# A change to a kernel

A Trainium2 kernel in raw Bass. Each change is traced through the code before it is run; then its result is given, and at the end why.

## The inputs

From the reference program:

~~~python
D_MODEL = 1024
BATCH = 1
SEQ = 256
DEPTH = 2
N_MIXERS = 2
N_A_LAYERS = (DEPTH + 1) // 2
N_B_LAYERS = DEPTH // 2
N_HEADS = 16
HEAD_DIM = 64
N_KV_HEADS = 4
GROUP = N_HEADS // N_KV_HEADS
IDX_HEADS = 8
IDX_DIM = 64
TOPK_MAX = 256
Q_BLOCK = 128
Q_W = N_HEADS * HEAD_DIM
KV_W = N_KV_HEADS * HEAD_DIM
IQ_W = IDX_HEADS * IDX_DIM
DSA_WIDTHS = (Q_W, KV_W, KV_W, IQ_W, IDX_DIM, IDX_HEADS)
DSA_IN = sum(DSA_WIDTHS)
DSA_SPLITS = tuple(int(s) for s in np.cumsum(DSA_WIDTHS)[:-1])
RWKV_HEAD = 64
RWKV_HEADS = D_MODEL // RWKV_HEAD
DECAY_LORA = 64
AAA_LORA = 64
GATE_LORA = 160
GN_EPS = 64e-5
D_FF = 2816
N_MOD = 9
RMS_EPS = 1e-6
kernel_name = "hybrid_dsa_rwkv7_macaron_adaln"
~~~

The reference program's inputs, by name, type and shape:

~~~text
x: float32 [1, 256, 1024]
c: float32 [1, 1024]
ada_w: float32 [2, 1024, 9216]
ada_b: float32 [2, 9216]
ffn_w_gu: float32 [2, 2, 1024, 5632]
ffn_w_down: float32 [2, 2, 2816, 1024]
dsa_w_in: float32 [1, 1024, 2120]
dsa_q_norm: float32 [1, 64]
dsa_k_norm: float32 [1, 64]
dsa_ik_norm: float32 [1, 64]
dsa_w_out: float32 [1, 1024, 1024]
rwkv_mu: float32 [1, 6, 1024]
rwkv_w_rkv: float32 [1, 3, 1024, 1024]
rwkv_w0: float32 [1, 1024]
rwkv_w1: float32 [1, 1024, 64]
rwkv_w2: float32 [1, 64, 1024]
rwkv_a0: float32 [1, 1024]
rwkv_a1: float32 [1, 1024, 64]
rwkv_a2: float32 [1, 64, 1024]
rwkv_g1: float32 [1, 1024, 160]
rwkv_g2: float32 [1, 160, 1024]
rwkv_k_k: float32 [1, 1024]
rwkv_k_a: float32 [1, 1024]
rwkv_r_k: float32 [1, 16, 64]
rwkv_ln_w: float32 [1, 1024]
rwkv_ln_b: float32 [1, 1024]
rwkv_w_out: float32 [1, 1024, 1024]
~~~

## The kernel

This version passes the check below. Parts that the changes do not touch are left out, as marked.

~~~python
from contextlib import ExitStack
import concourse.bass as bass
from concourse import mybir
P = 128
F32 = mybir.dt.float32
F32R = mybir.dt.float32r
BF16 = mybir.dt.bfloat16
ALU = mybir.AluOpType
ACT = mybir.ActivationFunctionType
AX = mybir.AxisListType
RMS_EPS = 1e-6
def trunk(nc, a, out):
    SEQ, D = a["x"].shape[1:]
    TT = SEQ // P
    KD = D // P
    FF = a["ffn_w_down"].shape[2]
    FB = 256
    NB = FF // FB
    HD = 64
    QH = a["dsa_w_out"].shape[1] // HD
    KVH = 4
    IH = 8
    TOPK = min(256, SEQ // 4)
    DSA_SMALL = HD + IH
    CH = 32
    NC = SEQ // CH
    RH = a["rwkv_r_k"].shape[1]
    WA, GL = a["rwkv_w1"].shape[2], a["rwkv_g1"].shape[2]
    DECAY = 0.6065306597126334
    GN_EPS = 64e-5
    NEG = -3.0e38
    TAKEN = -3.4e38
    HIDDEN = -1.0e30
    HALF = 512
    NMOD = a["ada_w"].shape[2] // D
    HV = NMOD * D // HALF
    assert TT == 2 and KD == 8 and FF == NB * FB and NB == 11
    FFN_BLOCK0 = (0, 18, 29, 48)
    ADA_FRONT = 5
    ADA_FFN = ((5, NB), (18, NB), (29, 7), (36, 0))
    ctx = ExitStack()
    with ctx:
        ctx.enter_context(nc.allow_non_contiguous_dma(reason="columns of small vectors"))
        def sb(name, shape, dt=F32):
            return ctx.enter_context(nc.sbuf_tensor(name, shape, dt))
        def sem(name):
            return ctx.enter_context(nc.semaphore(name))
        top = {"at": -(-nc.sbuf_base // 64) * 64}
        def place(name, shape, dt=F32, at=None):
            size = 1
            for n in shape[1:]:
                size *= n
            size *= 2 if dt == BF16 else 4
            start = top["at"] if at is None else at
            t = nc.alloc_sbuf_tensor_at(name, shape, dt, offset=start)
            if at is None:
                top["at"] = -(-(start + size) // 32) * 32
            return t
# ... lines 59 to 63 left out
        mods = place("mods", [P, HV, HALF])
# ... lines 65 to 69 left out
        ones = place("ones", [P, P])
        ccol = place("ccol", [P, KD])
        cact = place("cact", [P, KD])
        stat = place("stat", [P, 16])
# ... lines 74 to 95 left out
        ada_acc = place("ada_acc", [P, HALF])
# ... lines 97 to 126 left out
        AR = place("AR", [P, KD, TT, 2, P], at=gu_at)
# ... lines 128 to 130 left out
        U = place("U", [P, TT, D], at=gu_at + 56 * K1)
        WT = place("WT", [P, KD, SEQ], at=xT_at)
# ... lines 133 to 145 left out
        S = place("S", [P, KD, HD], at=r0 + 16384)
# ... lines 147 to 156 left out
        bank = [ctx.enter_context(nc.psum_tensor(f"bank{i}", [P, HALF], F32)) for i in range(8)]
        acc = [[bank[0], bank[1]], [bank[2], bank[3]]]
        G = [bank[4], bank[5]]
        TB = [bank[6], bank[7]]
# ... lines 161 to 167 left out
        ada_in = [sem(f"ada_in_{i}") for i in range(4)]
        bias_in = sem("bias_in")
        ada_step = sem("ada_step")
        ada_sum = sem("ada_sum")
        mods_ready = sem("mods_ready")
# ... lines 173 to 175 left out
        t_ready = [sem("t_ready_0"), sem("t_ready_1")]
        hT_hi_ready = [sem("hT_hi_0"), sem("hT_hi_1")]
        hT_ready = [sem("hT_ready_0"), sem("hT_ready_1")]
# ... lines 179 to 184 left out
        rstd_var = sem("rstd_var")
# ... lines 186 to 232 left out
        DSA_IN = [(2048, DSA_SMALL, lambda t: z_small[:, t, :]), (0, HALF, lambda t: z[:, t, 0:HALF]),
                  (HALF, HALF, lambda t: z[:, t, HALF:2 * HALF]), (2 * HALF, HALF, lambda t: z[:, t, 2 * HALF:3 * HALF]),
                  (3 * HALF, HALF, lambda t: z[:, t, 3 * HALF:4 * HALF])]
        GROUPS = [(0, "ik", None, 0), (1, "iq", 0, 0), (2, "iq", 1, 0), (3, "q", 0, 0), (6, "q", 0, 4), (7, "k", 0, 0),
                  (0, "k", 1, 0), (1, "q", 1, 0), (2, "q", 1, 4)]
        SCORES = [(4, 0, (0, 2, 4, 6)), (5, 0, (1, 3, 5, 7)), (3, 1, (0, 2)), (6, 1, (4, 6)), (7, 1, (1, 3)), (0, 1, (5, 7))]
        V0 = 2 * HALF + KVH * HD
        V_BLOCK, R_BLOCK, K_BLOCK, RWKV_OUT0 = 40, 42, 44, 46
        inv_dram = [nc.dram_tensor(f"inverse_{i}", [TT * 4 * RH, CH * CH], F32, kind="Internal").ap() for i in range(2)]
        g_ready_rwkv = sem("g_ready_rwkv")
        def blocks_of(f):
            n = ADA_FFN[f][1]
            if n in (0, NB):
                return [(0, 3, False), (3, 6, True), (9, 2, False)]
            return [(0, 3, False), (3, 4, True), (7, 4, False)]
        def run_blocks(eng, f, step):
            for first, count, loop in blocks_of(f):
                nv = ADA_FFN[f][1]
                if not loop:
                    for b in range(first, first + count):
                        step(b, b % 2, b < nv)
                else:
                    with eng.Fori(first, first + count - 1, 2) as b:
                        step(b, first % 2, first < nv)
                        step(b + 1, (first + 1) % 2, first < nv)
        block = ctx.enter_context(nc.Block())
        @block.sync
        def _(sp):
            x = a["x"].rearrange("b (t p) d -> p (b t) d", p=P)
            sp.dma_start(ccol[:], a["c"].rearrange("b (k p) -> p (b k)", p=P)).then_inc(c_in, 16)
            sp.dma_start(h[:], x).then_inc(h_in, 16)
            def slot_free(n, i, first):
                if not first:
                    sp.wait_ge(split[i], n)
            def load_block(n, i, left, right, first=False):
                slot_free(n, i, first)
                dst = raw[:, i, :].rearrange("p (k g c) -> p k g c", k=4, g=2)
                sp.dma_start(dst[:, :, 0, :], left).then_inc(raw_in[i], 16)
                sp.dma_start(dst[:, :, 1, :], right).then_inc(raw_in[i], 16)
            def load_mixer_block(n, w, cols):
                width = cols.stop - cols.start
                for i in range(2):
                    slot_free(n, i, False)
                    dst = raw[:, i, 0:4 * width].rearrange("p (k c) -> p k c", k=4)
                    src = w.rearrange("(k p) c -> p k c", p=P)
                    for j in range(2):
                        sp.dma_start(dst[:, 2 * j:2 * j + 2, :], src[:, 4 * i + 2 * j:4 * i + 2 * j + 2, cols]
                                     ).then_inc(raw_in[i], 16)
            def dsa():
                for i, name in enumerate(("dsa_q_norm", "dsa_k_norm", "dsa_ik_norm")):
                    for e in range(2):
                        sp.dma_start(head_gain[e * HD:(e + 1) * HD, i:i + 1], a[name].rearrange("l c -> c l")
                                     ).then_inc(gains_in, 16)
                for i, (c0, width, _) in enumerate(DSA_IN):
                    load_mixer_block(DSA_BLOCK0 + i, a["dsa_w_in"][0], slice(c0, c0 + width))
                for i in range(2):
                    load_mixer_block(DSA_OUT0 + i, a["dsa_w_out"][0], slice(i * HALF, (i + 1) * HALF))
            def ffn(f):
                layer, j = divmod(f, 2)
                n0 = FFN_BLOCK0[f]
                def gate_up(b, n):
                    for i in range(2):
                        rows = ffn_gu[layer, j, :, 4 * i:4 * i + 4, :, bass.ds(b * FB, FB)]
                        load_block(n, i, rows[:, :, 0, :], rows[:, :, 1, :], isinstance(n, int) and n == 0)
                def step(b, odd, ada):
                    if isinstance(b, int) and b == 0:
                        gate_up(0, n0)
                    if not (isinstance(b, int) and b == NB - 1):
                        gate_up(b + 1, n0 + b + 1)
                    slot_free(f * NB + b, 2, isinstance(b, int) and f * NB + b == 0)
                    sp.dma_start(raw[:, 2, :].rearrange("p (t d) -> p t d", t=2),
                                 ffn_dn[layer, j, :, bass.ds(b * 2, 2), :]).then_inc(raw_in[2], 16)
                run_blocks(sp, f, step)
            def rwkv(q):
# ... lines 307 to 312 left out
                sp.dma_start(cols[:, 4, :], r_k).then_inc(rwkv_in, 16)
                sp.wait_ge(ada_step, 36 * KD)
                for name, dst in (("rwkv_w1", w1), ("rwkv_a1", a1), ("rwkv_g1", g1)):
                    sp.dma_start(dst[:], a[name][0].rearrange("(k p) n -> p k n", p=P)).then_inc(lora1_in, 16)
                load_mixer_block(V_BLOCK, a["rwkv_w_rkv"][0, 2], slice(0, HALF))
                sp.wait_ge(uT_ready, 4)
# ... lines 319 to 328 left out
                def dram_block(i, t, c):
                    rows = slice((4 * t + c) * RH, (4 * t + c + 1) * RH)
                    return inv_dram[i][rows, :].rearrange("h (s u) -> s h u", s=CH)
                def sbuf_block(t, c):
                    return inv[c * CH:(c + 1) * CH, t, :, c * CH:(c + 1) * CH]
# ... lines 334 to 357 left out
        def _(pool):
            nc.gpsimd.memset(ident[:], 0.0).then_inc(consts, 1)
            nc.gpsimd.memset(ones[:], 1.0).then_inc(consts, 1)
            nc.gpsimd.memset(ada_bias[:], 0.0).then_inc(consts, 1)
            pool.wait_ge(consts, 3)
            nc.gpsimd.affine_select(out=ident[:], in_=ident[:], compare_op=ALU.not_equal, fill=1.0, base=0,
                                    pattern=[[-1, P]], channel_multiplier=1).then_inc(consts, 1)
            def causal(made, counts, buf, fill, masked):
                for t in range(TT):
                    pool.wait_ge(made, counts[t])
                    own = buf[:, t, t * P:(t + 1) * P]
                    nc.gpsimd.affine_select(out=own, in_=own, compare_op=ALU.is_ge, fill=fill, base=0,
                                            pattern=[[-1, P]], channel_multiplier=1).then_inc(masked, 1)
            nc.gpsimd.memset(masks[:], 1.0).then_inc(masks_made, 1)
            nc.gpsimd.memset(block_ones[:], 1.0).then_inc(masks_made, 1)
            made = {"masks": 2}
            def select(view, base, pattern, multiplier):
                pool.wait_ge(masks_made, made["masks"])
                nc.gpsimd.affine_select(out=view, in_=view, compare_op=ALU.is_ge, fill=0.0, base=base, pattern=pattern,
                                        channel_multiplier=multiplier).then_inc(masks_made, 1)
                made["masks"] += 1
            for i in range(2):
                view = masks[:, i, :].rearrange("p (c u) -> p c u", u=CH)
                select(view, 0, [[-CH, 4], [0, CH]], 1)
                select(view, CH - 1, [[CH, 4], [0, CH]], -1)
                select(view, i - 1, [[CH, 4], [1, CH]], -1)
            view = block_ones[:].rearrange("p (e c) -> p e c", e=2)
            select(view, 0, [[-HD, 2], [0, HD]], 1)
            select(view, HD - 1, [[HD, 2], [0, HD]], -1)
            causal(relu_used, (2, 6), score, NEG, score_masked)
            causal(offset_ready, (1, 2), offset, HIDDEN, offset_masked)
        @block.tensor
        def _(pe):
            def ada_total(v, spread):
                pe.wait_ge(ada_step, v * KD + KD)
                nc.tensor.matmul(spread[:], ones[:], ada_acc[:], start=True, stop=True).then_inc(ada_sum, 1)
            def turn_x(q):
                for i in range(4):
                    pe.wait_ge(xn_ready, 4 * q + i + 1)
                    for k in range(4):
                        mm = nc.tensor.transpose(bank[4 + i][:, k * P:(k + 1) * P], xn[:, i % 2, k * P:(k + 1) * P],
                                                 ident[:])
                    mm.then_inc(xn_turned, 1)
            def products(out_ap, sta_hi, sta_lo, mov_hi, mov_lo, start, stop):
                nc.tensor.matmul(out_ap, sta_hi, mov_hi, start=start, stop=False, skip_group_check=True)
                nc.tensor.matmul(out_ap, sta_hi, mov_lo, start=False, stop=False, skip_group_check=True)
                return nc.tensor.matmul(out_ap, sta_lo, mov_hi, start=False, stop=stop, skip_group_check=True)
            def gate_up(n, par, half, width=HALF):
                tok = slice(half * P, (half + 1) * P)
                for k in range(KD):
                    if half == 0 and k % 4 == 0:
                        pe.wait_ge(split[k // 4], n + 1)
                    mm = products(G[half][:, 0:width], xT_hi[:, k, tok], xT_lo[:, k, tok],
                                  gu_hi[:, par, k, 0:width], gu_lo[:, par, k, 0:width], k == 0, k == KD - 1)
                mm.then_inc(g_ready[half], 1)
            def turn_hidden(ub, half, first=False):
                pe.wait_ge(hid_ready[half], ub + 1)
                if not first:
                    pe.wait_ge(hT_ready[half], ub)
                for t in range(2):
                    mm = nc.tensor.transpose(TB[half][:, t * P:(t + 1) * P], hid[:, half, t * P:(t + 1) * P], ident[:])
                mm.then_inc(t_ready[half], 1)
            def down(ub, half, start, stop):
                pe.wait_ge(hT_ready[half], ub + 1)
                if half == 0:
                    pe.wait_ge(split[2], ub + 1)
                for t in range(2):
                    for d in range(2):
                        cols = slice(d * HALF, (d + 1) * HALF)
                        mm = products(acc[half][d][:], hT_hi[:, half, t, :], hT_lo[:, half, t, :],
                                      dn_hi[:, t, cols], dn_lo[:, t, cols], start and t == 0, stop and t == 1)
                mm.then_inc(d_done[half], 1)
            def ffn(f, q):
                turn_x(q)
                pe.wait_ge(xT_ready, 4 * (q if q < 4 else q - 1) + 4)
                n0 = FFN_BLOCK0[f]
                v0, nv = ADA_FFN[f]
                def step(b, odd, ada):
                    ub, par = f * NB + b, (n0 + odd) % 2
                    peeled = isinstance(b, int)
                    if not (peeled and b == 0):
                        pe.wait_ge(hid_ready[0], ub)
                    gate_up(n0 + b, par, 0)
                    if not (peeled and b == 0):
                        turn_ada(b)
                        turn_hidden(ub - 1, 1, peeled and ub == 1)
                        down(ub - 1, 0, peeled and b == 1, False)
                        pe.wait_ge(hid_ready[1], ub)
                    gate_up(n0 + b, par, 1)
                    turn_hidden(ub, 0, peeled and ub == 0)
                    if not (peeled and b == 0):
                        down(ub - 1, 1, peeled and b == 1, False)
                    if ada:
                        if not (peeled and b == 0):
                            pe.wait_ge(hT_ready[1], ub)
                        ada_total(v0 + b, TB[1])
                def turn_ada(b):
                    if nv and not (isinstance(b, int) and b > nv):
                        pe.wait_ge(mods_ready, v0 + b)
                run_blocks(pe, f, step)
                last = f * NB + NB - 1
                turn_ada(NB)
                turn_hidden(last, 1)
                down(last, 0, False, True)
                down(last, 1, False, True)
            def dsa(q):
                turn_x(q)
                pe.wait_ge(xT_ready, 4 * q + 4)
                for i, (_, width, _) in enumerate(DSA_IN):
                    n = DSA_BLOCK0 + i
                    for half in range(TT):
                        if i:
                            pe.wait_ge(z_out[half], i)
                        gate_up(n, n % 2, half, width)
                    if i in (1, 2):
                        ada_total(15 + i, TB[i % 2])
                def turn_group(g):
                    b, what, t, first = GROUPS[g]
                    if what == "ik":
                        pe.wait_ge(small_normed, 1)
                        tiles = [ik_twice[:, t2].rearrange("p a c -> p (a c)") for t2 in range(TT)]
                    elif what == "k":
                        pe.wait_ge(k_normed, t + 1)
                        tiles = [k_twice[:, g2].rearrange("p a c -> p (a c)") for g2 in range(KVH)]
                    else:
                        if what == "q":
                            pe.wait_ge(q_normed, t + 1)
                        else:
                            pe.wait_ge(z_out[t], 5)
                        c0 = 0 if what == "q" else 3 * HALF
                        tiles = [z[:, t, c0 + (first + j) * P:c0 + (first + j + 1) * P] for j in range(4)]
                    if b >= 6:
                        pe.wait_ge(mods_ready, 18)
                    if g >= 6:
                        pe.wait_ge(group_out, g - 5)
                    for j, tile in enumerate(tiles):
                        mm = nc.tensor.transpose(bank[b][:, j * P:(j + 1) * P], tile, ident[:])
                    mm.then_inc(group_turned, 1)
# ... lines 496 to 498 left out
                for b, t, heads in SCORES:
                    keys = (t + 1) * P
                    pe.wait_ge(z_out[b - 4 if b in (4, 5) else 0], 5)
                    for j, hh in enumerate(heads):
                        rows = slice(hh % 2 * HD, hh % 2 * HD + HD)
# ... lines 504 to 535 left out
            def attend(hh):
                j, e = divmod(hh, 2)
                pe.wait_ge(probsT_ready, hh + 1)
                if e == 0 and j >= 2:
                    pe.wait_ge(oT_out, j - 1)
                v0 = V0 + hh // (QH // KVH) * HD
                out_rows = bank[6 + j % 2][e * HD:(e + 1) * HD, :]
                nc.tensor.matmul(out_rows[:, 0:SEQ], z[:, 0, v0:v0 + HD], probsT[:, hh % 2, 0:SEQ],
                                 start=True, stop=False, skip_group_check=True)
                nc.tensor.matmul(out_rows[:, P:SEQ], z[:, 1, v0:v0 + HD], probsT[:, hh % 2, SEQ:SEQ + P],
                                 start=False, stop=True, skip_group_check=True).then_inc(o_ready, 1)
# ... lines 547 to 650 left out
                def by_head(t, sta, mov, banks, sem_out):
                    for hh in range(RH):
                        mm = nc.tensor.matmul(banks[hh // 8][:, hh % 8 * HD:(hh % 8 + 1) * HD], sta(hh), mov(hh),
                                              start=True, stop=True)
                        if hh % 8 == 7:
                            mm.then_inc(sem_out, 1)
# ... lines 657 to 731 left out
            for v in range(ADA_FRONT):
                if v >= 2:
                    pe.wait_ge(mods_ready, v - 1)
                ada_total(v, TB[v % 2])
            ffn(0, 0)
# ... lines 737 to 742 left out
        def _(act):
            def load_ada(v, layer, hv, first=False):
                if not first:
                    act.wait_ge(ada_step, v * KD - KD + 1)
                act.dma_start(ada_bias[0:1, :], a["ada_b"][layer:layer + 1, bass.ds(hv * HALF, HALF)]
                              ).then_inc(bias_in, 16)
                for i in range(4):
                    if not first:
                        act.wait_ge(ada_step, v * KD + 2 * i - 6)
                    act.dma_start(ada_raw[:, i], ada_w[layer, :, 2 * i:2 * i + 2, bass.ds(hv * HALF, HALF)]
                                  ).then_inc(ada_in[i], 16)
            def copy_mods(v, hv, spread):
                act.wait_ge(ada_sum, v + 1)
                nc.scalar.copy(mods[:, bass.ds(hv, 1), :].rearrange("p a n -> p (a n)"), spread[:]).then_inc(mods_ready, 1)
            def round_block(n, par, first=False, width=HALF):
                if not first:
                    act.wait_ge(g_ready[1], n - 1)
                for i in range(2):
                    act.wait_ge(raw_in[i], 32 * n + 32)
                    nc.scalar.copy(gu_hi[:, par, 4 * i:4 * i + 4, 0:width],
                                   raw[:, i, 0:4 * width].rearrange("p (k c) -> p k c", k=4)).then_inc(hi_ready[i], 1)
            def round_down(ub, first):
                if not first:
                    act.wait_ge(d_done[1], ub)
                act.wait_ge(raw_in[2], 16 * ub + 16)
                nc.scalar.copy(dn_hi[:], raw[:, 2, :].rearrange("p (t d) -> p t d", t=2)
                               ).then_inc(hi_ready[2], 1)
            def silu(n, ub, half, first=False):
                act.wait_ge(g_ready[half], n + 1)
                if not first:
                    act.wait_ge(t_ready[half], ub)
                nc.scalar.activation(hid[:, half, :], G[half][:, 0:FB], ACT.Silu).then_inc(silu_done[half], 1)
            def round_hidden(ub, half, first=False):
                act.wait_ge(t_ready[half], ub + 1)
                if not first:
                    act.wait_ge(d_done[half], ub)
                nc.scalar.copy(hT_hi[:, half], TB[half][:, 0:2 * P].rearrange("p (t c) -> p t c", t=2)
                               ).then_inc(hT_hi_ready[half], 1)
            def modulate(q, plain=False):
                act.wait_ge(h_in, 16)
                if q:
                    act.wait_ge(h_ready, 4 * q)
                for t in range(TT):
                    if t:
                        act.wait_ge(square_sum, TT * q + t)
                    nc.scalar.activation(junk[:], h[:, t, :], ACT.Square,
                                         accum_out=stat[:, t:t + 1]).then_inc(square_sum, 1)
                act.wait_ge(rstd_var, q + 1)
                nc.scalar.activation(stat[:, 4:6], stat[:, 2:4], ACT.Sqrt).then_inc(root, 1)
                for i in range(4):
                    act.wait_ge(xn_turned, 4 * q + i + 1)
                    if plain:
                        nc.scalar.copy(uT[:, 4 * (i % 2):4 * (i % 2) + 4, (i // 2) * P:(i // 2 + 1) * P],
                                       bank[4 + i][:].rearrange("p (k c) -> p k c", k=4)).then_inc(uT_ready, 1)
                        continue
                    nc.scalar.copy(xT_hi[:, 4 * (i % 2):4 * (i % 2) + 4, (i // 2) * P:(i // 2 + 1) * P],
                                   bank[4 + i][:].rearrange("p (k c) -> p k c", k=4)).then_inc(xT_hi_ready, 1)
            def dsa(q):
                def round_in(i):
                    n = DSA_BLOCK0 + i
                    round_block(n, n % 2, width=DSA_IN[i][1] if i < len(DSA_IN) else HALF)
                round_in(0)
                load_ada(16, 0, 16)
                modulate(q)
                round_in(1)
                for i, (_, width, dst) in enumerate(DSA_IN):
                    for half in range(TT):
                        act.wait_ge(g_ready[half], DSA_BLOCK0 + i + 1)
                        nc.scalar.copy(dst(half), G[half][:, 0:width]).then_inc(z_out[half], 1)
                    round_in(i + 2)
                    if i in (1, 2):
                        copy_mods(15 + i, 15 + i, TB[i % 2])
                    if i == 0:
                        load_ada(17, 0, 17)
                    else:
                        roots = {1: (0, 2), 2: (16, 16 + 2 * QH), 3: (4, 4 + 2 * KVH)}.get(i)
                        if roots:
                            r = dstat[:, roots[0]:roots[1]]
                            act.wait_ge(mean_ready, i)
                            nc.scalar.activation(r, r, ACT.Sqrt).then_inc(mean_root, 1)
                act.wait_ge(gains_in, 6 * 16)
                for g, (b, what, t, first) in enumerate(GROUPS):
                    act.wait_ge(group_turned, g + 1)
                    gain = {"q": 0, "k": 1, "ik": 2, "iq": None}[what]
                    src = bank[b][:].rearrange("p (j c) -> p j c", j=4)
                    if what == "ik":
                        dst, src = ikT[:], bank[b][:, 0:SEQ]
                    elif what == "q":
                        dst = qT[:, first:first + 4, t * P:(t + 1) * P]
                    else:
                        dst = (kT if what == "k" else iqT)[:, :, t * P:(t + 1) * P]
                    if gain is None:
                        nc.scalar.copy(dst, src).then_inc(group_out, 1)
                    else:
                        nc.scalar.activation(dst, src, ACT.Copy, scale=head_gain[:, gain:gain + 1]).then_inc(group_out, 1)
                for i, (b, _, _) in enumerate(SCORES):
                    act.wait_ge(scores_ready, i + 1)
                    act.wait_ge(k_normed, TT)
                    if i >= 2:
                        act.wait_ge(relu_used, i - 1)
                    nc.scalar.activation(relu[:, i % 2, :], bank[b][:], ACT.Relu).then_inc(relu_ready, 1)
                for i in range(2 * QH + 1):
                    if i < 2 * QH:
                        t = i % 2
                        act.wait_ge(max_ready, i + 1)
                        nc.scalar.activation(probs[:, i % 4, 0:(t + 1) * P], probs[:, i % 4, 0:(t + 1) * P], ACT.Exp,
                                             bias=dstat[:, 8 + i % 4:9 + i % 4],
                                             accum_out=dstat[:, 12 + i % 4:13 + i % 4]).then_inc(exp_ready, 1)
                    if i >= 4 and i % 2 == 0:
                        turned_probs(i // 2 - 2)
                for hh in range(QH - 1, QH):
                    turned_probs(hh)
                act.wait_ge(oT_out, QH // 2)
                for i in range(2):
                    ks = slice(4 * i, 4 * i + 4)
                    nc.scalar.copy(xT_hi[:, ks, :], oT[i]).then_inc(oT_hi_ready, 1)
            def turned_probs(hh):
                act.wait_ge(probs_turned, 2 * hh + 2)
                if hh >= 2:
                    act.wait_ge(o_ready, hh - 1)
                nc.scalar.copy(probsT[:, hh % 2, :], bank[4 + hh % 2][:, 0:3 * P]).then_inc(probsT_ready, 1)
            def rwkv(q):
                def r_in(n):
                    round_block(n, n % 2)
# ... lines 867 to 882 left out
                def round_mix(i):
                    act.wait_ge(mix_ready, 4 + i)
                    if i:
                        act.wait_ge(g_ready[1], V_BLOCK + 2 * i)
                    else:
                        act.wait_ge(lora_ready, 4)
                    for half in range(2):
                        ks = slice(4 * half, 4 * half + 4)
                        nc.scalar.copy(xT_hi[:, ks, :], mix[2][:, ks, :]).then_inc(mix_hi_ready, 1)
# ... lines 892 to 924 left out
                for i in range(12):
                    what, t, d = i // 4, i // 2 % 2, i % 2
                    act.wait_ge(tok_turned, i + 1)
                    nc.scalar.copy(tok[:, what, t, d * HALF:(d + 1) * HALF], bank[5 + i % 3][:]).then_inc(tok_out, 1)
                for t in range(TT):
                    for d in range(2):
                        act.wait_ge(x1_ready, 2 * t + d + 1)
                        nc.scalar.copy(U[:, t, d * HALF:(d + 1) * HALF], bank[6 + d][:]).then_inc(x1_out, 1)
                    for d in range(2):
                        act.wait_ge(u0_ready, 2 * t + d + 1)
                        nc.scalar.copy(U0[:, t, d * HALF:(d + 1) * HALF], bank[6 + d][:]).then_inc(u0_out, 1)
                    for d in range(2):
                        act.wait_ge(wt_ready, 2 * t + d + 1)
# ... lines 938 to 957 left out
            def ffn(f, q=None):
                if q is not None:
                    round_block(FFN_BLOCK0[f], FFN_BLOCK0[f] % 2)
                    modulate(q)
                n0 = FFN_BLOCK0[f]
                v0, nv = ADA_FFN[f]
                def step(b, odd, ada):
                    ub, n = f * NB + b, n0 + b
                    peeled = isinstance(b, int)
                    if not (peeled and b == 0):
                        silu(n - 1, ub - 1, 1, peeled and ub == 1)
                        round_hidden(ub - 1, 0, peeled and ub == 1)
                        round_down(ub - 1, peeled and ub == 1)
                        if nv and not (peeled and b > nv):
                            copy_mods(v0 + b - 1, v0 % HV + b - 1, TB[1])
                    if ada:
                        load_ada(v0 + b, v0 // HV, v0 % HV + b)
                    if not (peeled and b == NB - 1):
                        round_block(n + 1, (n0 + odd + 1) % 2, peeled and n == 0)
                    silu(n, ub, 0, peeled and ub == 0)
                    if not (peeled and b == 0):
                        round_hidden(ub - 1, 1, peeled and ub == 1)
                run_blocks(act, f, step)
                last = f * NB + NB - 1
                silu(n0 + NB - 1, last, 1)
                round_hidden(last, 0)
                round_down(last, False)
                if nv == NB:
                    copy_mods(v0 + NB - 1, v0 % HV + NB - 1, TB[1])
                round_hidden(last, 1)
            act.wait_ge(c_in, 16)
            nc.scalar.activation(cact[:], ccol[:], ACT.Silu).then_inc(c_ready, 1)
            act.wait_ge(consts, 4)
            for v in range(ADA_FRONT):
                load_ada(v, 0, v, v == 0)
                if v:
                    copy_mods(v - 1, v - 1, TB[(v - 1) % 2])
                else:
                    round_block(0, 0, True)
            copy_mods(ADA_FRONT - 1, ADA_FRONT - 1, TB[(ADA_FRONT - 1) % 2])
            modulate(0)
            ffn(0)
            dsa(1)
            ffn(1, 2)
            ffn(2, 3)
            rwkv(4)
            ffn(3, 5)
        @block.vector
        def _(dve):
            count = {"step": 0, "root": 0}
            def chain(ins):
                count["step"] += 1
                ins.then_inc(dve_step, 1)
                dve.wait_ge(dve_step, count["step"])
            def ada_products(v, first=False):
                dve.wait_ge(bias_in, 16 * v + 16)
                if not first:
                    dve.wait_ge(ada_sum, v)
                for k in range(KD):
                    if k % 2 == 0:
                        dve.wait_ge(ada_in[k // 2], 16 * v + 16)
                    if k:
                        dve.wait_ge(ada_step, v * KD + k)
                    nc.vector.scalar_tensor_tensor(out=ada_acc[:], in0=ada_raw[:, k // 2, k % 2, :],
                                                   scalar=cact[:, k:k + 1], in1=ada_acc[:] if k else ada_bias[:],
                                                   op0=ALU.mult, op1=ALU.add).then_inc(ada_step, 1)
            def rest_of_block(n, par, width=HALF):
                for i in range(2):
                    ks = slice(4 * i, 4 * i + 4)
                    dve.wait_ge(hi_ready[i], n + 1)
                    nc.vector.tensor_tensor(gu_lo[:, par, ks, 0:width],
                                            raw[:, i, 0:4 * width].rearrange("p (k c) -> p k c", k=4),
                                            gu_hi[:, par, ks, 0:width].bitcast(F32), ALU.subtract).then_inc(split[i], 1)
            def rest_of_down(ub):
                dve.wait_ge(hi_ready[2], ub + 1)
                nc.vector.tensor_tensor(dn_lo[:], raw[:, 2, :].rearrange("p (t d) -> p t d", t=2),
                                        dn_hi[:].bitcast(F32), ALU.subtract).then_inc(split[2], 1)
            def times_up(ub, half):
                dve.wait_ge(silu_done[half], ub + 1)
                nc.vector.tensor_tensor(hid[:, half, :], hid[:, half, :], G[half][:, FB:2 * FB], ALU.mult
                                        ).then_inc(hid_ready[half], 1)
            def rest_of_hidden(ub, half):
                dve.wait_ge(hT_hi_ready[half], ub + 1)
                nc.vector.tensor_tensor(hT_lo[:, half], TB[half][:, 0:2 * P].rearrange("p (t c) -> p t c", t=2),
                                        hT_hi[:, half].bitcast(F32), ALU.subtract).then_inc(hT_ready[half], 1)
            def modulate(q, shift, scale, mods_made, plain=False):
                dve.wait_ge(square_sum, TT * (q + 1))
                chain(nc.vector.tensor_scalar(stat[:, 2:4], stat[:, 0:2], 1.0 / D, RMS_EPS, ALU.mult, ALU.add))
                nc.vector.tensor_scalar(stat[:, 2:4], stat[:, 2:4], 1.0, None, ALU.mult).then_inc(rstd_var, 1)
                dve.wait_ge(root, q + 1)
                chain(nc.vector.reciprocal(stat[:, 6:8], stat[:, 4:6]))
                dve.wait_ge(mods_ready, mods_made)
                for i in range(4):
                    t, d = divmod(i, 2)
                    if i >= 2:
                        dve.wait_ge(xn_turned, 4 * q + i - 1)
                    chain(nc.vector.scalar_tensor_tensor(out=xn[:, d], in0=mods[:, 2 * scale + d], scalar=1.0,
                                                         in1=h[:, t, d * HALF:(d + 1) * HALF], op0=ALU.add, op1=ALU.mult))
                    nc.vector.scalar_tensor_tensor(out=xn[:, d], in0=xn[:, d], scalar=stat[:, 6 + t:7 + t],
                                                   in1=mods[:, 2 * shift + d], op0=ALU.mult, op1=ALU.add
                                                   ).then_inc(xn_ready, 1)
                if plain:
                    return
                made = 4 * (q if q < 4 else q - 1)
                for i in range(4):
                    t, d = divmod(i, 2)
                    dve.wait_ge(xT_hi_ready, made + i + 1)
                    part = (slice(None), slice(4 * d, 4 * d + 4), slice(t * P, (t + 1) * P))
                    nc.vector.tensor_tensor(xT_lo[part], bank[4 + i][:].rearrange("p (k c) -> p k c", k=4),
                                            xT_hi[part].bitcast(F32), ALU.subtract).then_inc(xT_ready, 1)
            def residual(q, gate, factor, mods_made):
                dve.wait_ge(mods_ready, mods_made)
                for i in range(4):
                    t, d = divmod(i, 2)
                    cols = slice(d * HALF, (d + 1) * HALF)
                    chain(nc.vector.scalar_tensor_tensor(out=xn[:, d], in0=acc[t][d][:], scalar=factor,
                                                         in1=mods[:, 2 * gate + d], op0=ALU.mult, op1=ALU.mult))
                    nc.vector.tensor_tensor(h[:, t, cols], h[:, t, cols], xn[:, d], ALU.add).then_inc(h_ready, 1)
            def rwkv(q):
                def rest_in(n):
                    rest_of_block(n, n % 2)
# ... lines 1079 to 1086 left out
                nc.vector.tensor_tensor(xxT[:, :, 1:SEQ], uT[:, :, 0:SEQ - 1], uT[:, :, 1:SEQ], ALU.subtract
                                        ).then_inc(zeroed, 1)
                nc.vector.tensor_scalar(xxT[:, :, 0:1], uT[:, :, 0:1], -1.0, None, ALU.mult).then_inc(zeroed, 1)
                dve.wait_ge(zeroed, 4)
                def mix_in(i, dst):
                    for k in range(KD):
                        ins = nc.vector.scalar_tensor_tensor(out=dst[:, k, :], in0=xxT[:, k, :], scalar=mu[:, i, k:k + 1],
                                                             in1=uT[:, k, :], op0=ALU.mult, op1=ALU.add)
                    ins.then_inc(mix_ready, 1)
                def rest_of_mix(i):
                    for half in range(2):
                        ks = slice(4 * half, 4 * half + 4)
                        dve.wait_ge(mix_hi_ready, 2 * i + half + 1)
                        ins = nc.vector.tensor_tensor(xT_lo[:, ks, :], mix[2][:, ks, :], xT_hi[:, ks, :].bitcast(F32),
                                                      ALU.subtract)
                    ins.then_inc(mix_split, 1)
# ... lines 1103 to 1171 left out
                def pairs_in(t):
                    for hh in range(RH):
                        n = t * RH + hh
                        dve.wait_ge(pairs_mm, n + 1)
                        b = bank[(0, 4)[hh % 2] + hh // 2 % 2]
                        chain(nc.vector.tensor_tensor(pairs[:, hh, 0, :], b[:, 0:P], masks[:, 1, :], ALU.mult))
                        nc.vector.tensor_tensor(pairs[:, hh, 1:3, :], b[:, P:3 * P].rearrange("p (a c) -> p a c", a=2),
                                                masks[:], ALU.mult).then_inc(pairs_out, 1)
# ... lines 1180 to 1263 left out
            def ffn(f, q):
                if f:
                    rest_of_block(FFN_BLOCK0[f], FFN_BLOCK0[f] % 2)
                    modulate(q, *((0, 1) if f % 2 == 0 else (6, 7)), (18, 18, 29, 36)[f])
                n0 = FFN_BLOCK0[f]
                v0, nv = ADA_FFN[f]
                def step(b, odd, ada):
                    ub, n = f * NB + b, n0 + b
                    peeled = isinstance(b, int)
                    if not (peeled and b == 0):
                        times_up(ub - 1, 1)
                        rest_of_hidden(ub - 1, 0)
                        rest_of_down(ub - 1)
                    if not (peeled and b == NB - 1):
                        rest_of_block(n + 1, (n0 + odd + 1) % 2)
                    times_up(ub, 0)
                    if not (peeled and b == 0):
                        rest_of_hidden(ub - 1, 1)
                    if ada:
                        ada_products(v0 + b)
                run_blocks(dve, f, step)
                last = f * NB + NB - 1
                times_up(last, 1)
                rest_of_hidden(last, 0)
                rest_of_down(last)
                rest_of_hidden(last, 1)
                for half in range(2):
                    dve.wait_ge(d_done[half], last + 1)
                residual(q, 2 if f % 2 == 0 else 8, 0.5, v0 + nv)
            def head_norms(srcs, heads, s0):
# ... lines 1294 to 1298 left out
                r = dstat[:, s0:s0 + len(srcs) * heads]
                nc.vector.tensor_scalar(r, r, 1.0 / HD, RMS_EPS, ALU.mult, ALU.add).then_inc(mean_ready, 1)
                count["root"] += 1
                dve.wait_ge(mean_root, count["root"])
# ... lines 1303 to 1305 left out
            def dsa(q):
                def rest_in(i):
                    n = DSA_BLOCK0 + i
                    rest_of_block(n, n % 2, DSA_IN[i][1] if i < len(DSA_IN) else HALF)
                def heads_of(ap):
                    return ap.rearrange("p (h c) -> p h c", c=HD)
                rest_in(0)
                modulate(q, 3, 4, 16)
                rest_in(1)
                ada_products(16)
                rest_in(2)
                ada_products(17)
                rest_in(3)
                for t in range(TT):
# ... lines 1320 to 1324 left out
                head_w = z_small[:, :, HD:HD + IH]
                nc.vector.tensor_scalar(head_w, head_w, IH ** -0.5 * HD ** -0.5, None, ALU.mult).then_inc(small_normed, 1)
                rest_in(4)
                for t in range(TT):
# ... lines 1329 to 1372 left out
                for i in range(2 * QH + 1):
# ... lines 1374 to 1385 left out
                    if i:
# ... lines 1387 to 1390 left out
                        p = probs[:, k % 4, 0:(k % 2 + 1) * P]
                        nc.vector.tensor_scalar(p, p, total, None, ALU.mult).then_inc(probs_ready, 1)
                    if i >= 10 and i % 4 == 2:
                        heads_out((i - 10) // 4)
# ... lines 1395 to 1408 left out
            def heads_out(j):
                dve.wait_ge(o_ready, 2 * j + 2)
                nc.vector.tensor_copy(oT[j // 4][:, j % 4, :], bank[6 + j % 2][:, 0:SEQ]).then_inc(oT_out, 1)
            dve.wait_ge(consts, 4)
            dve.wait_ge(c_ready, 1)
            for v in range(ADA_FRONT):
                ada_products(v, v == 0)
                if v == 0:
                    rest_of_block(0, 0)
            modulate(0, 0, 1, 4)
            ffn(0, 0)
            dsa(1)
            ffn(1, 2)
            ffn(2, 3)
            rwkv(4)
            ffn(3, 5)
_INS = ['x', 'c', 'ada_w', 'ada_b', 'ffn_w_gu', 'ffn_w_down', 'dsa_w_in', 'dsa_q_norm', 'dsa_k_norm', 'dsa_ik_norm',
        'dsa_w_out', 'rwkv_mu', 'rwkv_w_rkv', 'rwkv_w0', 'rwkv_w1', 'rwkv_w2', 'rwkv_a0', 'rwkv_a1', 'rwkv_a2',
        'rwkv_g1', 'rwkv_g2', 'rwkv_k_k', 'rwkv_k_a', 'rwkv_r_k', 'rwkv_ln_w', 'rwkv_ln_b', 'rwkv_w_out']
_OUT = ((1, 256, 1024), 'float32')
def kernel(**inputs):
# ... lines 1430 to 1435 left out
    for name in _INS:
        v = _np.ascontiguousarray(inputs[name])
        arrays[f"in_{name}_dram"] = v
        args[name] = nc.dram_tensor(f"in_{name}_dram", v.shape, _mybir.dt.from_np(v.dtype), kind="ExternalInput").ap()
    out = nc.dram_tensor("out_0_dram", _OUT[0], _mybir.dt.from_np(_np.dtype(_OUT[1])), kind="ExternalOutput").ap()
# ... lines 1441 to 1444 left out
~~~

## The check

Each version is built for the chip and then run in the instruction-level simulator with its race detector on. The run must end, and the outputs must be finite and agree with the reference within bounds. A version can fail by a data race, a semaphore race, a deadlock, NaN or inf, wrong values, a read of memory that it has not written, or a refusal by the build. The simulator fills memory that was never written with NaN and refuses most reads of bytes that still belong to an earlier tile.

## Change 1, to the kernel above

~~~diff
--- before.py
+++ after.py
@@ -36,8 +36,8 @@
     HV = NMOD * D // HALF
     assert TT == 2 and KD == 8 and FF == NB * FB and NB == 11
     FFN_BLOCK0 = (0, 18, 29, 48)
-    ADA_FRONT = 5
-    ADA_FFN = ((5, NB), (18, NB), (29, 7), (36, 0))
+    ADA_FRONT = 4
+    ADA_FFN = ((4, NB), (18, NB), (29, 7), (36, 0))
     ctx = ExitStack()
     with ctx:
         ctx.enter_context(nc.allow_non_contiguous_dma(reason="columns of small vectors"))
@@ -260,6 +260,7 @@
         def _(sp):
             x = a["x"].rearrange("b (t p) d -> p (b t) d", p=P)
             sp.dma_start(ccol[:], a["c"].rearrange("b (k p) -> p (b k)", p=P)).then_inc(c_in, 16)
+            sp.wait_ge(ada_in[3], 16 * (ADA_FRONT - 1))
             sp.dma_start(h[:], x).then_inc(h_in, 16)
             def slot_free(n, i, first):
                 if not first:
@@ -297,6 +298,8 @@
                 def step(b, odd, ada):
                     if isinstance(b, int) and b == 0:
                         gate_up(0, n0)
+                    if isinstance(b, int) and f == 0 and b == 0:
+                        sp.wait_ge(ada_in[3], 16 * ADA_FRONT)
                     if not (isinstance(b, int) and b == NB - 1):
                         gate_up(b + 1, n0 + b + 1)
                     slot_free(f * NB + b, 2, isinstance(b, int) and f * NB + b == 0)
@@ -439,26 +442,24 @@
                         pe.wait_ge(hid_ready[0], ub)
                     gate_up(n0 + b, par, 0)
                     if not (peeled and b == 0):
-                        turn_ada(b)
                         turn_hidden(ub - 1, 1, peeled and ub == 1)
+                        if nv and not (peeled and b > nv):
+                            pe.wait_ge(hT_ready[0], ub)
+                            ada_total(v0 + b - 1, TB[0])
                         down(ub - 1, 0, peeled and b == 1, False)
                         pe.wait_ge(hid_ready[1], ub)
                     gate_up(n0 + b, par, 1)
+                    if nv and not (peeled and (b == 0 or b > nv)):
+                        pe.wait_ge(mods_ready, v0 + b)
                     turn_hidden(ub, 0, peeled and ub == 0)
                     if not (peeled and b == 0):
                         down(ub - 1, 1, peeled and b == 1, False)
-                    if ada:
-                        if not (peeled and b == 0):
-                            pe.wait_ge(hT_ready[1], ub)
-                        ada_total(v0 + b, TB[1])
-                def turn_ada(b):
-                    if nv and not (isinstance(b, int) and b > nv):
-                        pe.wait_ge(mods_ready, v0 + b)
                 run_blocks(pe, f, step)
                 last = f * NB + NB - 1
-                turn_ada(NB)
                 turn_hidden(last, 1)
                 down(last, 0, False, True)
+                if nv == NB:
+                    ada_total(v0 + NB - 1, TB[0])
                 down(last, 1, False, True)
             def dsa(q):
                 turn_x(q)
@@ -469,8 +470,8 @@
                         if i:
                             pe.wait_ge(z_out[half], i)
                         gate_up(n, n % 2, half, width)
-                    if i in (1, 2):
-                        ada_total(15 + i, TB[i % 2])
+                    if i in (0, 1, 2):
+                        ada_total(15 + i, TB[(i + 1) % 2])
                 def turn_group(g):
                     b, what, t, first = GROUPS[g]
                     if what == "ik":
@@ -778,7 +779,7 @@
                     act.wait_ge(d_done[half], ub)
                 nc.scalar.copy(hT_hi[:, half], TB[half][:, 0:2 * P].rearrange("p (t c) -> p t c", t=2)
                                ).then_inc(hT_hi_ready[half], 1)
-            def modulate(q, plain=False):
+            def squares_of_h(q):
                 act.wait_ge(h_in, 16)
                 if q:
                     act.wait_ge(h_ready, 4 * q)
@@ -787,6 +788,9 @@
                         act.wait_ge(square_sum, TT * q + t)
                     nc.scalar.activation(junk[:], h[:, t, :], ACT.Square,
                                          accum_out=stat[:, t:t + 1]).then_inc(square_sum, 1)
+            def modulate(q, plain=False, squares_taken=False):
+                if not squares_taken:
+                    squares_of_h(q)
                 act.wait_ge(rstd_var, q + 1)
                 nc.scalar.activation(stat[:, 4:6], stat[:, 2:4], ACT.Sqrt).then_inc(root, 1)
                 for i in range(4):
@@ -802,7 +806,7 @@
                     n = DSA_BLOCK0 + i
                     round_block(n, n % 2, width=DSA_IN[i][1] if i < len(DSA_IN) else HALF)
                 round_in(0)
-                load_ada(16, 0, 16)
+                load_ada(15, 0, 15)
                 modulate(q)
                 round_in(1)
                 for i, (_, width, dst) in enumerate(DSA_IN):
@@ -810,11 +814,11 @@
                         act.wait_ge(g_ready[half], DSA_BLOCK0 + i + 1)
                         nc.scalar.copy(dst(half), G[half][:, 0:width]).then_inc(z_out[half], 1)
                     round_in(i + 2)
-                    if i in (1, 2):
-                        copy_mods(15 + i, 15 + i, TB[i % 2])
-                    if i == 0:
-                        load_ada(17, 0, 17)
-                    else:
+                    if i in (0, 1, 2):
+                        copy_mods(15 + i, 15 + i, TB[(i + 1) % 2])
+                    if i in (0, 1):
+                        load_ada(16 + i, 0, 16 + i)
+                    if i:
                         roots = {1: (0, 2), 2: (16, 16 + 2 * QH), 3: (4, 4 + 2 * KVH)}.get(i)
                         if roots:
                             r = dstat[:, roots[0]:roots[1]]
@@ -968,8 +972,6 @@
                         silu(n - 1, ub - 1, 1, peeled and ub == 1)
                         round_hidden(ub - 1, 0, peeled and ub == 1)
                         round_down(ub - 1, peeled and ub == 1)
-                        if nv and not (peeled and b > nv):
-                            copy_mods(v0 + b - 1, v0 % HV + b - 1, TB[1])
                     if ada:
                         load_ada(v0 + b, v0 // HV, v0 % HV + b)
                     if not (peeled and b == NB - 1):
@@ -977,14 +979,16 @@
                     silu(n, ub, 0, peeled and ub == 0)
                     if not (peeled and b == 0):
                         round_hidden(ub - 1, 1, peeled and ub == 1)
+                        if nv and not (peeled and b > nv):
+                            copy_mods(v0 + b - 1, v0 % HV + b - 1, TB[0])
                 run_blocks(act, f, step)
                 last = f * NB + NB - 1
                 silu(n0 + NB - 1, last, 1)
                 round_hidden(last, 0)
                 round_down(last, False)
+                round_hidden(last, 1)
                 if nv == NB:
-                    copy_mods(v0 + NB - 1, v0 % HV + NB - 1, TB[1])
-                round_hidden(last, 1)
+                    copy_mods(v0 + NB - 1, v0 % HV + NB - 1, TB[0])
             act.wait_ge(c_in, 16)
             nc.scalar.activation(cact[:], ccol[:], ACT.Silu).then_inc(c_ready, 1)
             act.wait_ge(consts, 4)
@@ -992,10 +996,10 @@
                 load_ada(v, 0, v, v == 0)
                 if v:
                     copy_mods(v - 1, v - 1, TB[(v - 1) % 2])
-                else:
-                    round_block(0, 0, True)
+            squares_of_h(0)
             copy_mods(ADA_FRONT - 1, ADA_FRONT - 1, TB[(ADA_FRONT - 1) % 2])
-            modulate(0)
+            round_block(0, 0, True)
+            modulate(0, squares_taken=True)
             ffn(0)
             dsa(1)
             ffn(1, 2)
@@ -1042,8 +1046,8 @@
                                         hT_hi[:, half].bitcast(F32), ALU.subtract).then_inc(hT_ready[half], 1)
             def modulate(q, shift, scale, mods_made, plain=False):
                 dve.wait_ge(square_sum, TT * (q + 1))
-                chain(nc.vector.tensor_scalar(stat[:, 2:4], stat[:, 0:2], 1.0 / D, RMS_EPS, ALU.mult, ALU.add))
-                nc.vector.tensor_scalar(stat[:, 2:4], stat[:, 2:4], 1.0, None, ALU.mult).then_inc(rstd_var, 1)
+                nc.vector.tensor_scalar(stat[:, 2:4], stat[:, 0:2], 1.0 / D, RMS_EPS, ALU.mult, ALU.add
+                                        ).then_inc(rstd_var, 1)
                 dve.wait_ge(root, q + 1)
                 chain(nc.vector.reciprocal(stat[:, 6:8], stat[:, 4:6]))
                 dve.wait_ge(mods_ready, mods_made)
@@ -1310,7 +1314,8 @@
                 def heads_of(ap):
                     return ap.rearrange("p (h c) -> p h c", c=HD)
                 rest_in(0)
-                modulate(q, 3, 4, 16)
+                modulate(q, 3, 4, 15)
+                ada_products(15)
                 rest_in(1)
                 ada_products(16)
                 rest_in(2)
@@ -1413,9 +1418,8 @@
             dve.wait_ge(c_ready, 1)
             for v in range(ADA_FRONT):
                 ada_products(v, v == 0)
-                if v == 0:
-                    rest_of_block(0, 0)
             modulate(0, 0, 1, 4)
+            rest_of_block(0, 0)
             ffn(0, 0)
             dsa(1)
             ffn(1, 2)
~~~

### Trace

1. Hunks in order.
 - Constants: ADA_FRONT is 4, and ffn 0 carries vectors 4..14.
 - SP: the `h` load waits `ada_in[3]` at 48. In ffn 0, block 1's load waits it at 64.
 - PE ffn: `turn_ada` is gone. The ada matmul moves one step later into TB[0] (bank 6), with waits on `hT_ready[0]` and `mods_ready`.
 - PE dsa: vectors 15, 16, 17 use banks 7, 6, 7.
 - ACT: `squares_of_h` is split out of `modulate`. dsa loads and copies 15..17. ffn `copy_mods` moves after `round_hidden(ub - 1, 1)`. The front is reordered.
 - DVE: the second `tensor_scalar` and its chain go. `ada_products(15)` is added in dsa. `rest_of_block(0, 0)` moves after `modulate(0)`.

2. Vector numbering. The front makes 0..3, ffn 0 makes 4..14, dsa 15..17, ffn 1 18..28 and ffn 2 29..35. HV is 9*1024/512 = 18, so `v0 // HV` and `v0 % HV` for v0 = 4 give layer 0 and columns 4..14. `modulate(0, 0, 1, 4)` reads mods 0..3, and count 4 covers them. ffn 0's residual reads 4,5 and waits 15. dsa's `modulate(q, 3, 4, 15)` reads 6..9. ffn 1 reads 12..15 and waits 18. The count chain has no hole.

3. Does the new SP wait hang the start? `ccol` is issued before it. ACT issues loads 0, 1, 2, 3 with copies 0 and 1 between and copy 2 after load 3. Load 2 needs `ada_step` up to 16 (products 1), which need `ada_sum` 1 from PE, and none of these needs `h`. So `ada_in[3]` reaches 48 and `h` loads. ACT then stands at `act.wait_ge(h_in, 16)` with load 3 already issued, so 64 is also reached. SP issues block 0 before waiting 64, so `round_block(0, 0, True)` gets `raw_in` 32.
 Could another increment satisfy 48? Load 3's last piece is issued only at `ada_step` >= 24, which DVE reaches after its own wait on `ada_in[3]` at 48. Two of these DMAs are never in flight together, so the hazard the Trainium skill's DMA page gives for a shared semaphore does not arise.

4. The rest of the front. ACT order: squares, `copy_mods(3)`, `round_block(0)`, then `rstd_var`. DVE order: products 0..3, `square_sum` 2, `rstd_var`, `root`, `mods_ready` 4, the xn passes, then `rest_of_block(0, 0)`. Copy 3 needs `ada_sum` 4, and PE's total 3 waits `mods_ready` 2; both are available before. `hi_ready` for block 0 comes before ACT's Sqrt. SP's block 1 waits `split` 1, after modulate, and ACT needs it only in ffn step 0. PE's `gate_up(0)` waits the same `split`. No cycle appears.

5. What does `junk` overlay now that squares run with load 3 in flight? Its placement is left out. The old dsa issued `load_ada(16, 0, 16)` and then `modulate(q)`, so squares already ran beside loads into `ada_raw` and `ada_bias`. `ada_acc` is placed without an `at`. The old front also held block 0's rounded weights across the squares. The printed lines show no overlap.

6. The removed DVE instruction. `stat[:, 2:4]` is now written once and signals `rstd_var` itself; ACT's Sqrt waits it. `chain` counts through `count["step"]`, so its total shrinks consistently. The reciprocal waits `root`. The next round's squares wait `h_ready`, far behind. The old multiply by 1.0 changed no value.

7. FFN bank 6, trip b=1 of ffn 0 (ub=1). PE does gate_up half 0, `turn_hidden(0, 1)` into bank 7, then waits `hT_ready[0]` >= 1. That is DVE's subtract from bank 6, itself after ACT's `hT_hi_ready`; both readers are finished. `ada_total(4, TB[0])` waits `ada_step` 40 from DVE's step 0. After gate_up half 1 PE waits `mods_ready` 5, which is ACT's copy 4, and only then does `turn_hidden(1, 0)` write bank 6.
 Middle trip b=5: total 8, `hT_ready[0]` 5, `mods_ready` 9. Last, b=10: total 13, `mods_ready` 14. Epilogue: `down(last, 0)` waits `hT_ready[0]` at 11, then total 14 writes bank 6.
 dsa's `turn_x` writes bank 6 only after xn, which waits `mods_ready` 15. It holds for every trip.

8. Bank 7 after `turn_ada` is removed. That wait guarded ada sums in bank 7; none are left there in the FFN. `turn_hidden(ub - 1, 1)` keeps `hT_ready[1]` >= ub-1. On the first trips the `xT_ready` wait covers turn_x's readers.

9. Does the later copy deadlock a step? ACT step b: `silu(ub-1, 1)`, `round_hidden(ub-1, 0)`, `round_down`, load v0+b (needs all of products v0+b-1, end of DVE step b-1), `round_block(n+1)`, `silu(ub, 0)`, `round_hidden(ub-1, 1)`, copy v0+b-1. PE reaches that total after `turn_hidden(ub-1, 1)`, needing `hid_ready[1]` = ub and `hT_ready[0]` = ub, made at the start of DVE step b from the first two ACT items. PE's `mods_ready` wait comes after gate_up half 1, and the copy needs neither that nor `turn_hidden(ub, 0)`. DVE's `ada_products(v0+b)` waits `ada_sum` v0+b, the same total. Progress is acyclic.

10. ffn 2, nv = 7: totals and copies at b = 1..7 make 29..35, and the loop 3..6 is wholly inside. b = 8 skips through `b > nv`. The epilogue skips since 7 is not NB. ffn 3 has nv = 0 and every guard is false.

11. dsa. Load 15 waits `ada_step` 113..120, satisfied by products 14. DVE's `ada_products(15)` waits `ada_sum` 15 from PE's epilogue. PE at i=0 writes bank 7 after `xT_ready` 8, so turn_x's readers are done. Load 16 follows copy 15; load 17 follows copy 16 and precedes `mean_ready` 1, which DVE reaches only after products 17 and `rest_in(3)`. `round_in(3)` precedes both. No cycle.

12. Bank 7 is used twice, at i=0 and i=2: is copy 15 finished before total 17? PE's gate_up at i=2 waits `z_out[half]` at 2. ACT signals that with its i=1 copy, issued after copy 15 on the same queue. The Trainium skill calls the ScalarE queue strict FIFO, and engine updates fire on completion. Kernel code leans on the same kind of order where `mix_in` signals only its last instruction, though that is DVE. No explicit `mods_ready` wait stands here, making this the thinnest ordering, but the read precedes the signalled copy. Later, bank 6 and 7 groups wait `mods_ready` 18.

13. Left-out lines in dsa and rwkv could hold other counts; the printed `ada_step` wait of 36*KD still equals the total. No new operand form appears: `ada_total` and the copies keep their shapes, only the bank changes.

14. No fault follows from the printed lines. The riskiest access is total 17 into bank 7, closed by `pe.wait_ge(z_out[half], i)` with ACT's order. The FFN reuse of bank 6 is closed by `pe.wait_ge(mods_ready, v0 + b)`. The forecast is a pass, with a small remaining risk of a race report at step 12.

Verdict before the run: it passes the check (chance of passing: 85 in 100).

### Result

The version passed the check.

## Why change 1 passed

A near version failed with a data race:

~~~text
PsumBankConflict: PSUM bank conflict (core 0): PE WRITE(bank6) and the earlier Activation READ(bank6) both use PSUM bank 6, partitions 0-31, and nothing orders them: the earlier instruction is Activation instruction #44 and engine PE is only synchronized with Activation instructions through #42.
Prior Instruction I-6098 : ACT TensorCopy wait:S[t_ready_0]>=1 out=[dt.float32r@hT_hi_71_set:[[512, 128], [1, 256]]] in=[dt.float32@bank6_set:[[512, 128], [1, 256]]]  update:S[hT_hi_0]++1
[cut]
~~~

From that version to this one (the hunks that bear on the fault; 4 others are left out):

~~~diff
--- before.py
+++ after.py
@@ -395,11 +395,4 @@
                 pe.wait_ge(ada_step, v * KD + KD)
                 nc.tensor.matmul(spread[:], ones[:], ada_acc[:], start=True, stop=True).then_inc(ada_sum, 1)
-            def ada_total_beside(v):
-                pe.wait_ge(mods_ready, v)
-                pe.wait_ge(ada_step, v * KD + KD)
-                for half in range(2):
-                    mm = nc.tensor.matmul(TB[half][:, 2 * P:4 * P], ones[:], ada_acc[:, half * 2 * P:(half + 1) * 2 * P],
-                                          start=True, stop=True)
-                mm.then_inc(ada_sum, 1)
             def turn_x(q):
                 for i in range(4):
@@ -450,10 +443,13 @@
                     gate_up(n0 + b, par, 0)
                     if not (peeled and b == 0):
+                        turn_hidden(ub - 1, 1, peeled and ub == 1)
                         if nv and not (peeled and b > nv):
-                            ada_total_beside(v0 + b - 1)
-                        turn_hidden(ub - 1, 1, peeled and ub == 1)
+                            pe.wait_ge(hT_ready[0], ub)
+                            ada_total(v0 + b - 1, TB[0])
                         down(ub - 1, 0, peeled and b == 1, False)
                         pe.wait_ge(hid_ready[1], ub)
                     gate_up(n0 + b, par, 1)
+                    if nv and not (peeled and (b == 0 or b > nv)):
+                        pe.wait_ge(mods_ready, v0 + b)
                     turn_hidden(ub, 0, peeled and ub == 0)
                     if not (peeled and b == 0):
~~~

The likeliest break is the ada sum moving into TB[0], bank 6, which holds the turned hidden tile until ACT's `round_hidden(ub - 1, 0)` and DVE's `rest_of_hidden(ub - 1, 0)` have read it. `pe.wait_ge(hT_ready[0], ub)` keeps it right: DVE raises that count after its own read, and it waits `hT_hi_ready` from ACT's read. At ub = 1 PE needs 1. In the other direction, `pe.wait_ge(mods_ready, v0 + b)` holds `turn_hidden(ub, 0)` until the sum is copied out.

The near version's `ada_total_beside` wrote columns `2 * P:4 * P` of both TB banks after waiting only for `mods_ready` and `ada_step`. The message names an ACT copy into hT_hi that waits `t_ready_0` at 1, which is `round_hidden(0, 0)`; the PE write is likely that function's TB[0] matmul at b = 1. Disjoint columns did not help. The rule, in the message and the Trainium skill's PSUM page, goes by bank and 32-partition quadrant. The kernel before the change used bank 7 for these sums, waiting `hT_ready[1]` where it summed and, through `turn_ada`, `mods_ready` before the next transpose.

On a chip. No chip run of this version is shown, and a pass in the simulator leaves that open.

The trace in hindsight. The forecast was right. Step 7 decided it: it closes bank 6 with `hT_ready[0]` before the sum and `mods_ready` after it. Recounted: b = 1 gives 1, ada_step 40 and mods_ready 5; b = 5 gives total 8 and 9; b = 10 gives total 13 and 14; the epilogue gives 11 and total 14. Loads 2 and 3 at ada_step 16 and 24, and load 15 at 113 to 120, also recount.

Step 5 rests on left-out placements and on the earlier order; step 11 rests partly on left-out lines of dsa and `head_norms`. The pass settles, for the checker, the doubt kept in step 12 about total 17 in bank 7.

To carry over. When a matmul is moved into a PSUM bank that other engines still read, find the wait that follows the last of those reads and the wait that holds the next write until the new result is read; separate columns of one bank do not replace either.
